# A change to a kernel

A Trainium2 kernel in raw Bass. Each change is traced through the code before it is run; then its result is given, and at the end why.

## The inputs

From the reference program:

~~~python
D_MODEL = 1024
BATCH = 1
SEQ = 512
DEPTH = 1
CHUNK = 64
N_HEADS = 8
HEAD_DIM = 64
D_ATTN = N_HEADS * HEAD_DIM
LEFT_CHUNKS = 8
BAND = (LEFT_CHUNKS + 1) * CHUNK
REL_CLIP = 128
N_REL = 2 * REL_CLIP + 1
D_CONV = D_MODEL // 2
CONV_W = 31
N_BRANCH = 2
D_IN = 2 * D_CONV + 3 * D_ATTN + N_BRANCH * D_MODEL
PEER_HEADS = 8
PEER_NKEYS = 128
PEER_N = PEER_NKEYS * PEER_NKEYS
PEER_DQ = 256
PEER_DH = PEER_DQ // 2
PEER_TOPK = 16
PEER_BLOCK = 128
EPS = 1e-6
NEG_INF = -1e30
kernel_name = 'hybrid_conv_chunkattn_peer_adaln'
_drawn_inputs = setup_inputs
def setup_inputs(seed: int = 0) -> dict:
    key = jax.random.key(seed)
    ks = jax.random.split(key, 24)
    f32 = jnp.float32
    def nrm(k, shape, scale):
        return jax.random.normal(k, shape, f32) * scale
    L, D = DEPTH, D_MODEL
    return {
        'x': nrm(ks[0], (BATCH, SEQ, D), 1.0),
        'c': nrm(ks[1], (BATCH, D), 1.0),
        'w_ada': nrm(ks[2], (L, D, 6 * D), 0.5 * D ** -0.5),
        'b_ada': nrm(ks[3], (L, 6 * D), 0.02),
        'norm1_g': 1.0 + nrm(ks[4], (L, D), 0.1),
        'norm2_g': 1.0 + nrm(ks[5], (L, D), 0.1),
        'w_in': nrm(ks[6], (L, D, D_IN), D ** -0.5),
        'conv_dw': nrm(ks[7], (L, CONV_W, D_CONV), CONV_W ** -0.5),
        'conv_b': nrm(ks[8], (L, D_CONV), 0.02),
        'conv_ln_g': 1.0 + nrm(ks[9], (L, D_CONV), 0.1),
        'conv_ln_b': nrm(ks[10], (L, D_CONV), 0.02),
        'w_conv_out': nrm(ks[11], (L, D_CONV, D), D_CONV ** -0.5),
        'q_norm_g': 1.0 + nrm(ks[12], (L, HEAD_DIM), 0.1),
        'k_norm_g': 1.0 + nrm(ks[13], (L, HEAD_DIM), 0.1),
        'rel_bias': nrm(ks[14], (L, N_HEADS, N_REL), 0.5),
        'w_attn_out': nrm(ks[15], (L, D_ATTN, D), D_ATTN ** -0.5),
        'w_out': nrm(ks[16], (L, D, D), D ** -0.5),
        'peer_wq': nrm(ks[17], (L, D, PEER_HEADS * PEER_DQ), D ** -0.5),
        'peer_keys': nrm(ks[18], (L, PEER_HEADS, 2, PEER_NKEYS, PEER_DH), PEER_DH ** -0.5),
        'peer_u': nrm(ks[19], (L, PEER_N, D), D ** -0.5),
        'peer_v': nrm(ks[20], (L, PEER_N, D), PEER_HEADS ** -0.5),
    }
def setup_inputs(seed=0):
    import zlib
    import numpy as np
    out = dict(_drawn_inputs(seed))
    spreads = {}
    factors = {'b_ada': 4.096,
     'norm1_g': 4.14,
     'norm2_g': 2.697,
     'conv_b': 8.0,
     'conv_ln_g': 4.216,
     'conv_ln_b': 23.077,
     'q_norm_g': 8.0,
     'k_norm_g': 8.0,
     'rel_bias': 4.995}
    for name, (base, spread) in spreads.items():
        noise = np.random.default_rng([zlib.crc32(name.encode()), seed]).standard_normal(out[name].shape)
        drawn = base * np.exp(spread * noise) if base else spread * noise
        out[name] = __import__('jax').numpy.asarray(drawn.astype(out[name].dtype))
    for name, factor in factors.items():
        out[name] = (out[name] * factor).astype(out[name].dtype)
    return out
~~~

## The kernel

This version passes the check below. Parts that the changes do not touch are left out, as marked.

~~~python
from contextlib import ExitStack
import numpy as np
import concourse.bass as bass
from concourse import mybir
ACT = mybir.ActivationFunctionType
ALU = mybir.AluOpType
AX = mybir.AxisListType
F32 = mybir.dt.float32
F32R = mybir.dt.float32r
U32 = mybir.dt.uint32
BF16 = mybir.dt.bfloat16
F16 = mybir.dt.float16
P = 128
T = 512
D = 1024
DC = D // P
TT = T // P
# ... lines 18 to 23 left out
PH = 8
TOPK = 16
NKEY = 128
LOWEST = -3.0e38
MASKED = -1e30
RING = 4
# ... lines 30 to 35 left out
PAR_COLS = _at
GLU0, QK0, V0, MIX0 = 0, 8, 16, 20
GATES_FIRST = 6
MIX = []
# ... lines 40 to 50 left out
TB = 32
# ... lines 52 to 55 left out
assert LAG == 6 and PAIR == 8
ND = T - P
# ... lines 58 to 76 stand in the diff
HB = 8
PARTS = 2
# ... lines 79 to 84 left out
LAP = 4
LAPS = STEPS // LAP
PICKS_LAP = PICKS // LAPS
ROWS = 8
# ... lines 89 to 95 stand in the diff
ADA = 6 * DC
ADA_FIRST = 2 * DC
# ... lines 98 to 104 left out
def block_program(nc, w_front, w_sh, w_ada, c_d, par_d, const_d, selt_d, x_d, toep_d, keys_d, u_d, v_d, u_rows_d, g_d, a_d, x2_d, cond_d, out_d):
    ctx = ExitStack()
    with ctx:
        def sb(name, shape, dt=F32):
            return ctx.enter_context(nc.sbuf_tensor("sb_" + name, shape, dt))
        def sem(name):
            return ctx.enter_context(nc.semaphore(name))
        w_hi = sb("w_hi", [P, RING, 1024], F32R)
# ... lines 113 to 120 stand in the diff
        par = sb("par", [P, PAR_COLS])
        const = sb("const", [P, 5 * P])
# ... lines 123 to 126 left out
        small = sb("small", [P, 160])
        scr = sb("scr", [P, 13952])
        ident = const[:, 0:P]
# ... lines 130 to 135 left out
        def at(off, shape):
            n = int(np.prod(shape))
            v = scr[:, off:off + n]
            if len(shape) == 2:
                return v.rearrange("p (a b) -> p a b", b=shape[1])
            if len(shape) == 3:
                return v.rearrange("p (a b c) -> p a b c", b=shape[1], c=shape[2])
            return v
# ... lines 144 to 181 left out
        ijw = [at(o, [3, P]) for o in (12544, 11008)]
        rank = wat(3456, P).bitcast(BF16).rearrange("p (c k) -> p c k", c=2)
        ranku = wat(3712, 2 * P).bitcast(U32).rearrange("p (c k) -> p c k", c=2)
# ... lines 185 to 193 left out
        rstart, rstart2 = wat(3584, P), wat(3968, P)
# ... lines 195 to 202 left out
        ga = at(11776, [2, ND])
        tiles = [[at((3 * s + k) * 4 * ND, [4 * ND]) for k in range(3)] for s in range(2)]
# ... lines 205 to 211 left out
        idx3 = at(13184, [2, P]).bitcast(U32)
        w3 = at(13440, [P])
        dot8 = at(13568, [2, PICKS_LAP])
# ... lines 215 to 220 stand in the diff
            return rows_b[:, slot, :] if slot < 4 else rows_a[:, slot - 4, :]
        def early_fills(slot):
# ... lines 223 to 232 left out
        bank = [ctx.enter_context(nc.psum_tensor(f"bank{b}", [P, 512], F32)) for b in range(8)]
# ... lines 234 to 237 left out
        UB = bank[4:8]
# ... lines 239 to 258 left out
        old_in = [sem(f"old_in{i}") for i in range(2)]
# ... lines 260 to 262 left out
        gw_out = [sem(f"gw_out{i}") for i in range(2)]
        out_in = [sem(f"out_in{i}") for i in range(2)]
        w_round = sem("w_round")
        w_split = sem("w_split")
        w_used = sem("w_used")
# ... lines 268 to 314 left out
        tk_ok = sem("tk_ok")
        ro_ok = sem("ro_ok")
        te_ok = sem("te_ok")
        ijw_ok = sem("ijw_ok")
        ijt_ok = sem("ijt_ok")
        ijt_cp = sem("ijt_cp")
        hot_ok = sem("hot_ok")
        g_ok = sem("g_ok")
        g_cp = sem("g_cp")
        ge_ok = sem("ge_ok")
# ... lines 325 to 329 left out
        x2_out = sem("x2_out")
# ... lines 331 to 337 left out
        o_sum = sem("o_sum")
        o_cp = [sem(f"o_cp{i}") for i in range(DT)]
# ... lines 340 to 345 stand in the diff
            if n < V0:
                return sq_ok, DC + n - QK0 + 1
            if n < MIX0:
                return v_ok, n - V0 + 1
            if n < WOUT0:
                kind = MIX[n - MIX0]
# ... lines 352 to 355 left out
        def _(sp):
            for i in range(2):
                half = slice(i * DC // 2, (i + 1) * DC // 2)
# ... lines 359 to 388 left out
            with sp.Fori(1, FRONT // RING) as turn:
                for slot in range(RING):
                    load(turn * RING + slot, slot, w_front[bass.ds(turn * RING + slot, 1)]).then_inc(w_in[slot], 16)
            with sp.Fori(0, G_FIRST // RING) as turn:
                for slot in range(RING):
# ... lines 394 to 405 stand in the diff
                if not first:
# ... lines 407 to 416 stand in the diff
                for i in range(2):
                    sp.wait_ge(a_out[i], lap * (16 * LAP // 2) + 16 * LAP // 2)
                sp.dma_start(a_old[s], a_d[bass.ds(lap * LAP, LAP)].rearrange("a p t -> p a t")).then_inc(at_in[s], 16)
            def lap_loads(lap, s, first=False, last=False):
                def unit_load(c, src):
                    slot = (STEP0 + c) % RING
                    load(lap * (3 * LAP) + (STEP0 + c), slot, src).then_inc(w_in[slot], 16)
                for k in range(LAP):
# ... lines 425 to 427 left out
                        old_a(lap + 1, 1 - s, first)
                    if not (last and k == LAP - 1):
# ... lines 430 to 436 stand in the diff
                    if k == (3 if first else 2) and not last:
                        new_g(lap + 1, 1 - s, first)
                    if k == 1 and last:
                        sp.wait_ge(c_mul, 2 * LAP * (LAPS - 1))
                        sp.wait_ge(x2_out, 16)
                        sp.dma_start(xend, x2_d.rearrange("c p t -> p c t")).then_inc(x2_in, 16)
# ... lines 443 to 454 left out
        def _(pool):
# ... lines 456 to 459 left out
            for h in range(HEADS):
# ... lines 461 to 466 left out
                nc.gpsimd.memset(toeps[h % 4][0:CHUNK, T - CHUNK:T], MASKED).then_inc(msk_ok, 1)
            pool.wait_ge(o_ok, HEADS * TT)
            pool.wait_ge(cond_out, 16)
            pool.dma_start(cond2, cond_d.to_broadcast([P, D])).then_inc(cond2_in, 16)
            for n in range(ADA_FIRST, ADA):
                if n >= ADA_FIRST + 2:
                    pool.wait_ge(ada_used, n - 1 - SH_ROW)
# ... lines 474 to 495 stand in the diff
                pool.indirect_dma_start(row(slot), None, v_rows_d if which else u_rows_d,
                                        bass.IndirectOffsetOnAxis(ap=idx3[:, which, k:k + 1], axis=0)
# ... lines 498 to 503 left out
            for step_ in range(STEPS):
                for which in range(2):
                    for k in range(2):
                        pick = 2 * step_ + k + (0 if which else EARLY_DOTS)
                        if pick < PICKS:
# ... lines 509 to 515 stand in the diff
                            n += 1
        def round_unit(act, n, slot):
            act.wait_ge(w_in[slot], 16 * (n // RING + 1) if isinstance(n, int) else n[1])
            nn = n if isinstance(n, int) else n[0]
            if not isinstance(n, int) or n >= RING:
                act.wait_ge(w_used, nn - RING + 1)
            nc.scalar.activation(w_hi[:, slot, :], stage[:, slot, :], ACT.Copy).then_inc(w_round, 1)
        @block.scalar
        def _(act):
# ... lines 525 to 630 left out
            def mix_evac(n):
                kind = MIX[n - MIX0]
# ... lines 633 to 676 left out
            for m in range(DC):
                norm_chunk(m, DC, small[:, 16 + m:17 + m], mod[:, 3 * DC + m:3 * DC + m + 1])
                if m in (5, DC - 1):
                    half = int(m == DC - 1)
                    act.wait_ge(ht_ok, 4 * half + 4)
                    nc.scalar.activation(htok[:, half * 512:half * 512 + 512], XB[half][:, :], ACT.Copy).then_inc(ht_cp, 1)
            def wq_evac(c):
                n = WQ0 + c
                act.wait_ge(w_used, n + 1)
                if c >= 2:
                    act.wait_ge(ks_ok, c - 1)
# ... lines 688 to 693 stand in the diff
                if c >= 1:
# ... lines 695 to 701 left out
            nc.scalar.activation(rank_of.rearrange("p (r c) -> p r c", c=P),
                                 iota16.rearrange("p (r o) -> p r o", o=1).to_broadcast([P, TOPK, P]),
                                 ACT.Copy).then_inc(ro_ok, 1)
            def slab(t, per, b, first=False):
                q = t * per + b
                if not first:
                    k = (b - 1) % 4
# ... lines 709 to 715 stand in the diff
                    act.wait_ge(ge_ok, q)
                    src, dst = ga[:, k % 2, :], a_d[bass.ds(q - 1, 1)].rearrange("a p t -> p (a t)")
                    act.dma_start(dst, src).then_inc(a_out[k % 2], 16)
            def list_copies(tt, pos):
                act.wait_ge(ijt_ok, tt + 1)
                for c in range(3):
                    src = UB[pos][:, c * P:(c + 1) * P]
                    if c < 2:
                        nc.scalar.activation(ijb[:, tt * TURN_BATCHES:(tt + 1) * TURN_BATCHES, c, :],
# ... lines 725 to 734 stand in the diff
                    list_copies(0, (LIST_SLAB + 2) % 4)
# ... lines 736 to 742 stand in the diff
                        s = part % 2
                        if o == 0 and not (first and part < 2):
                            act.wait_ge(gw_out[s], it * (16 * TURN_TOKENS // TB // 2) + 16 * (part // 2))
                        act.wait_ge(g_ok, it * (TURN_TOKENS // 4) + (j + 1))
                        nc.scalar.activation(gb[:, s, :, o:o + 4], bank[j % 4][:, :].rearrange("p (t j) -> p j t", t=4),
                                             ACT.Copy, scale=1.0 / GATE_UNIT).then_inc(g_cp, 1)
# ... lines 749 to 752 left out
            def c_high(idx, pos, unit):
                act.wait_ge(c_mul, idx + 1)
                act.wait_ge(w_used, unit - 3 * LAP + 1)
# ... lines 756 to 762 stand in the diff
                                     ).then_inc(g8_ok, 1)
            c_high(0, 0, STEP0)
            act.wait_ge(row_used, EARLY_DOTS)
            nc.scalar.activation(g3[:, 0:EARLY_DOTS], dot_early, ACT.Gelu).then_inc(g8_ok, AHEAD_LAPS)
            act.wait_ge(a_out[0], 16 * EARLY // 2)
# ... lines 768 to 803 left out
        def _(dve):
            count = {"step": 0}
            def link(ins):
                count["step"] += 1
                ins.then_inc(step, 1)
                dve.wait_ge(step, count["step"])
            def mark(ins):
                count["step"] += 1
                ins.then_inc(step, 1)
                return count["step"]
            def split_unit(n, slot):
                dve.wait_ge(w_round, n + 1)
                nc.vector.tensor_tensor(w_lo[:, slot, :], stage[:, slot, :], w_hi[:, slot, :].bitcast(F32),
                                        ALU.subtract).then_inc(w_split, 1)
# ... lines 818 to 898 left out
            def conv(first, n):
                for k in range(first, min(first + n, CC * TAPS)):
# ... lines 901 to 907 left out
                    else:
                        dve.wait_ge(tap_ok, k - 1)
                        ins = nc.vector.scalar_tensor_tensor(out=y[:, i, :], in0=src, scalar=wt, in1=y[:, i, :],
# ... lines 911 to 1061 left out
            for m in range(DC + 2):
                if m < DC:
                    normal(m)
# ... lines 1065 to 1071 stand in the diff
                for part in range(5):
                    for p in range(2):
# ... lines 1074 to 1089 left out
            def topk_pair(units):
                last = {}
                for u_, (tt, h) in enumerate(units):
                    chains = first_level(tt, h)
                    dve.wait_ge(step, max(chains.values()))
                    for a0, na, nb, off in CAND:
                        a = sv[:, tt, 2 * h, a0:a0 + na].rearrange("p (k o) -> p k o", o=1).to_broadcast([P, na, nb])
                        b = sv[:, tt, 2 * h + 1, 0:nb].rearrange("p (o k) -> p o k", o=1).to_broadcast([P, na, nb])
                        last[u_] = mark(nc.vector.tensor_tensor(cand[:, u_, off:off + na * nb].rearrange(
                            "p (a b) -> p a b", b=nb), a, b, ALU.add))
                for part in range(5):
                    for u_, (tt, h) in enumerate(units):
                        v, ix = top[:, tt, h, :], pos[:, tt, h, :]
                        dve.wait_ge(step, last[u_])
                        if part == 0:
                            ins = nc.vector.max(v[:, 0:8], cand[:, u_, :])
                        elif part == 1:
                            ins = nc.vector.max_index(ix[:, 0:8], v[:, 0:8], cand[:, u_, :])
                        elif part == 2:
                            ins = nc.vector.match_replace(cand2[:, u_, :], v[:, 0:8], cand[:, u_, :], LOWEST)
                        elif part == 3:
                            ins = nc.vector.max(v[:, 8:16], cand2[:, u_, :])
                        else:
                            ins = nc.vector.max_index(ix[:, 8:16], v[:, 8:16], cand2[:, u_, :])
                        last[u_] = mark(ins)
                dve.wait_ge(step, count["step"])
            def below_top(tt):
                link(nc.vector.tensor_copy(small[:, 80 + PH * tt:80 + PH * tt + PH], top[:, tt, :, 0]))
                nc.vector.tensor_tensor(top[:, tt, :, :], top[:, tt, :, :],
                                        small[:, 80 + PH * tt:80 + PH * tt + PH].rearrange(
                                            "p (h o) -> p h o", o=1).to_broadcast([P, PH, TOPK]), ALU.subtract
                                        ).then_inc(tk_ok, 1)
            def indices(tt, piece):
                part, rest = ((0, 0), (0, 1), (0, 2), (0, 3), (1, 2), (1, 3), (2, 2))[piece]
# ... lines 1124 to 1132 left out
                if part == 0 and rest == 1:
# ... lines 1134 to 1137 left out
                    by_pick = rank.rearrange("p c (k h) -> p c h k", h=PH)
                    link(nc.vector.tensor_copy(by_pick[:, 0, :, :], r8.rearrange("p (h k) -> p h k", h=PH)))
                    link(nc.vector.scalar_tensor_tensor(out=rstart, in0=r8, scalar=16.0, in1=rstart, op0=ALU.mult, op1=ALU.min))
# ... lines 1141 to 1148 stand in the diff
                                                 rank_of.rearrange("p (r c) -> p r c", c=P), ALU.is_equal))
                    six = sif.rearrange("p (two r o h) -> p two r o h", two=2, r=TOPK, o=1)[:, part, :, :, :]
# ... lines 1151 to 1197 stand in the diff
                t = wt[:, tt * P:(tt + 1) * P].rearrange("p (n t) -> p n t", t=HB)
                part = [bw[:, tt % 2, :, m, :] for m in range(PARTS)]
                link(nc.vector.tensor_scalar(part[0], t, GATE_UNIT, None, ALU.mult))
# ... lines 1201 to 1203 left out
            def hot_batch(it, n, first):
                s = n % 2
                if not (first and n < 2):
                    dve.wait_ge(g_ok, it * (TURN_TOKENS // 4) + 2 * (n - 1))
# ... lines 1208 to 1233 left out
            def c_low(idx, pos):
                dve.wait_ge(c_hi, idx + 1)
                nc.vector.tensor_tensor(mix_lo[:, pos % C_RING, 0:ND], cf[:, pos % 2, :],
                                        mix_hi[:, pos % C_RING, 0:ND].bitcast(F32), ALU.subtract).then_inc(c_lo, 1)
            def old_product(idx, pos, turns, s, k):
                dve.wait_ge(old_in[s], turns * 16)
                dve.wait_ge(at_in[s], turns * 16)
                c_product(idx, pos, a_old[s][:, k, :], g_old[s][:, :, k, :])
            def new_product(idx, pos, turns, s, k, gelus):
                dve.wait_ge(new_in[s], turns * 16)
# ... lines 1244 to 1261 stand in the diff
                split_unit(FRONT + G_LAST + b + 2, (FRONT + G_LAST + b + 2) % RING)
                if b < EARLY_DOTS:
# ... lines 1264 to 1268 left out
            def lap_ops(j, off, dots=True, last=False):
# ... lines 1270 to 1274 left out
                def add(k):
# ... lines 1276 to 1330 left out
        def _(pe):
# ... lines 1332 to 1338 left out
            def product(out, slot, dcs, rhs_hi, rhs_lo, col0=0, inside=None):
                for i, dc in enumerate(dcs):
                    if inside is not None and i == len(dcs) // 2:
                        inside()
                    w = slice(col0 + dc * P, col0 + (dc + 1) * P)
                    nc.tensor.matmul(out, w_hi[:, slot, w], rhs_hi[:, dc, :], start=(i == 0), stop=False)
                    nc.tensor.matmul(out, w_hi[:, slot, w], rhs_lo[:, dc, :], start=False, stop=False)
                    last = nc.tensor.matmul(out, w_lo[:, slot, w], rhs_hi[:, dc, :], start=False,
                                            stop=(i == len(dcs) - 1))
                return last
# ... lines 1349 to 1520 left out
            def mix_unit(n):
                kind = MIX[n - MIX0]
# ... lines 1523 to 1569 left out
            for m in range(DC + 2):
                if m < DC:
# ... lines 1572 to 1582 stand in the diff
            pe.wait_ge(sc_ok, 2 * PH)
            def slab(t, per, b):
                q = t * per + b
                pe.wait_ge(w_split, q + (FRONT + 1))
                if isinstance(q, int) and q < 4:
# ... lines 1588 to 1599 stand in the diff
                        nc.tensor.matmul(UB[(q + 2) % 4][:, c * P:(c + 1) * P], eights[:, c, r, :], ident16,
                                         start=(r == 0), stop=(r == TOPK // 2 - 1))
                nc.tensor.transpose(UB[(q + 2) % 4][:, 2 * P:3 * P], ijw[tt % 2][:, 2, :], ident).then_inc(ijt_ok, 1)
# ... lines 1603 to 1605 left out
            for q in range(LIST_SLAB // 4 * 4, G_FIRST + 1):
                if q == LIST_SLAB + 2:
                    pe.wait_ge(ijt_cp, 3)
                if q < G_FIRST:
                    slab(0, 4, q)
                if q == LIST_SLAB:
# ... lines 1612 to 1621 stand in the diff
                        if t % 4 == 0 and not (first and j < 4):
                            pe.wait_ge(g_cp, it * (TURN_TOKENS // 4) + (j - 3))
                        if t % HB == 0:
                            pe.wait_ge(hot_ok, it * TURN_BATCHES + n + 1)
# ... lines 1626 to 1630 left out
                        if t % 4 == 3:
                            last.then_inc(g_ok, 1)
            for it in range(G_TURNS):
                g_turn(it, it == 0)
            for q in range(G_LAST, EARLY):
                slab(0, 4, q)
# ... lines 1637 to 1643 stand in the diff
                    out, t = bank[half * DT + tt][:, :], slice(tt * P, (tt + 1) * P)
                    nc.tensor.matmul(out, mix_hi[:, c, t], w_hi[:, slot, w], start=first, stop=False)
# ... lines 1646 to 1650 left out
            def v_slab(n, slot, idx, c, first=False):
                pe.wait_ge(w_split, n + 1)
# ... lines 1653 to 1662 left out
            def last_slabs(n, slots, idx, c):
# ... lines 1664 to 1684 left out
                    turned_tile(m, 2).then_inc(t3_ok, 1)
# ... lines 1686 to 1692 stand in the diff
                    idx, n = lap * (2 * LAP) + 2 * k, lap * (3 * LAP) + (STEP0 + 3 * k)
# ... lines 1694 to 1705 left out
def layouts(i):
# ... lines 1707 to 1719 left out
    for kind in MIX:
# ... lines 1721 to 1724 left out
    par = np.concatenate([cols(w["b_ada"][0]), cols(w["norm1_g"][0]), cols(w["norm2_g"][0]), dw,
                          cols(w["conv_b"][0]), cols(w["conv_ln_g"][0]), cols(w["conv_ln_b"][0]),
                          np.tile(w["q_norm_g"][0], 2)[:, None], np.tile(w["k_norm_g"][0], 2)[:, None]], axis=1)
    const = np.zeros((P, 5 * P), np.float32)
    const[:, 0:P] = np.eye(P)
    const[:, P:2 * P] = np.arange(P)
    for part in range(2):
        const[0:64, 2 * P + 32 * part + 6] = 1.0
# ... lines 1733 to 1738 stand in the diff
            r = 64 * (m % 2) + 32 * part + m // 2 * 2
# ... lines 1740 to 1752 left out
def kernel(**inputs):
    import concourse.bacc as bacc
    from concourse.bass_utils import run_bass_kernel_spmd
# ... lines 1756 to 1762 stand in the diff
    cond_d = nc.dram_tensor("cond_scratch", (1, D), F32, kind="Internal").ap()
    block_program(nc, *aps, g_d, a_d, x2_d, cond_d, out_d)
    r = run_bass_kernel_spmd(nc, [{f"{k}_dram": a for k, a in arrays.items()}], core_ids=[0])
    return np.ascontiguousarray(r.results[0]["out_dram"].reshape(1, D, T).transpose(0, 2, 1))
~~~

## The check

Each version is built for the chip and then run in the instruction-level simulator with its race detector on. The run must end, and the outputs must be finite and agree with the reference within bounds. A version can fail by a data race, a semaphore race, a deadlock, NaN or inf, wrong values, a read of memory that it has not written, or a refusal by the build. The simulator fills memory that was never written with NaN and refuses most reads of bytes that still belong to an earlier tile.

## Change 1, to the kernel above

~~~diff
--- before.py
+++ after.py
@@ -58,19 +58,31 @@
 DT = ND // P
 GT = DT
 PICKS = PH * TOPK
+NS = 32
+NU = ND - NS
+GROUPS = P // NS
+SPICKS = PICKS // GROUPS
+ST = DT - 1
+ORDER = (ST, 0, 1, GT)
+LISTS_BEFORE = {ST: 0, 0: 0, 1: 1, GT: 2}
+S_ROWS = 6
 EARLY = 64
 STEPS = SLABS - EARLY
 CAND = ((0, 1, 16, 0), (1, 3, 8, 16), (4, 12, 4, 40))
 CANDS = 88
-EXP_SLAB = 15
+EXP_SLAB = 20
+EXP_FIRST = 8
 POOL_SLABS = 16
-LIST_SLAB = 18
-LIST_UNIT = 9
-PIECE_UNITS = (0, 1, 3, 4, 6, 7, 8)
-G_FIRST = 20
-G_UNITS = 12
+POOL_PARTS = 4
+LIST_SLAB = 22
+LIST_UNIT = 13
+PIECE_UNITS = ((1, 3, 5, 7, 9, 11, 12), (6, 8, 9, 10, 11, 13, 14))
+G_FIRST = 24
+G_UNITS = 16
 TURN_TOKENS = 4 * TB
-G_TURNS = ND // TURN_TOKENS
+G_TURNS = DT - 1
+DOT_UNITS = 22
+WEIGHT_UNIT = 26
 G_LAST = G_FIRST + G_TURNS * G_UNITS
 POOL_FIRST, POOL_LAST = WQ0 + 2, FRONT + POOL_SLABS
 assert G_LAST <= EARLY - 8 and G_UNITS % RING == 0
@@ -89,7 +101,7 @@
 AHEAD_LAPS = 1
 EARLY_DOTS = AHEAD_LAPS * PICKS_LAP
 DOT_LAPS = LAPS - AHEAD_LAPS
-assert TURN_TOKENS == P and G_FIRST + 2 == POOL_SLABS + 6
+assert TURN_TOKENS == P and G_FIRST + 2 == POOL_SLABS + 10
 EARLY_ROWS = (1, 2, 3)
 assert DOT_LAPS % 2 == 1
 C_RING = 8
@@ -113,8 +125,10 @@
         w_lo = sb("w_lo", [P, RING, 1024], F32R)
         act_hi = sb("act_hi", [P, DC, T], F32R)
         act_lo = sb("act_lo", [P, DC, T], F32R)
+        mix_at = nc.sbuf_base
         mix_hi = sb("mix_hi", [P, DC, T], F32R)
         mix_lo = sb("mix_lo", [P, DC, T], F32R)
+        spare = nc.alloc_sbuf_tensor_at("sb_spare", [P, 2 * DC * T], F32, offset=mix_at)
         stage = sb("stage", [P, RING, 1024])
         x = sb("x", [P, DC, T])
         wide = sb("wide", [P, DC, T])
@@ -215,6 +229,15 @@
         w8 = at(13584, [PICKS_LAP])
         dot_early = at(13592, [EARLY_DOTS])
         g3 = at(13696, [P])
+        s_row = [spare[:, k * D:(k + 1) * D] for k in range(S_ROWS)]
+        s_h = spare[:, 6144:6144 + D]
+        m_list = spare[:, 7168:7168 + 3 * PICKS].rearrange("p (c k) -> p c k", c=3)
+        s_list = spare[:, 7552:7552 + 3 * SPICKS].rearrange("p (c k) -> p c k", c=3)
+        s_dot = spare[:, 7648:7648 + SPICKS]
+        s_gelu = spare[:, 7680:7680 + SPICKS]
+        s_w = spare[:, 7712:7712 + SPICKS]
+        zeros = at(4096, [4 * P])
+        place = const[:, 3 * P + 16:3 * P + 17]
         xend = at(0, [DC, T])
         oend = at(3 * 4 * ND, [DT, 1024])
         def row(slot):
@@ -340,6 +363,19 @@
         i2_ok = sem("i2_ok")
         t3_ok = sem("t3_ok")
         fin_ok = sem("fin_ok")
+        gz_ok = sem("gz_ok")
+        gz_in = sem("gz_in")
+        one_ok = sem("one_ok")
+        ht2_ok = sem("ht2_ok")
+        hs_cp = sem("hs_cp")
+        st_ok = sem("st_ok")
+        sl_in = sem("sl_in")
+        d_out = sem("d_out")
+        s_out = sem("s_out")
+        sg_in = [sem(f"sg_in{i}") for i in range(S_ROWS)]
+        s_used = sem("s_used")
+        sd_ok = sem("sd_ok")
+        sw_ok = sem("sw_ok")
         def sums_read(n):
             if n < QK0:
                 return (sig_ok if n % 2 == 0 else u_ok), n // 2 + 1
@@ -394,12 +430,12 @@
                     load(turn * RING + (FRONT + slot), slot, u_d[bass.ds(turn * RING + slot, 1)]).then_inc(w_in[slot], 16)
             def gate_write(part):
                 sp.wait_ge(g_cp, (part + 1) * (TB // 4))
-                sp.dma_start(g_d[:, :, part:part + 1, :].rearrange("a p n m -> p a (n m)"),
+                sp.dma_start(g_d[:, :, part:part + 1, :].rearrange("p a n m -> p a (n m)"),
                              gb[:, part % 2, :, :].rearrange("p (a b) t -> p a (b t)", b=4)).then_inc(gw_out[part % 2], 16)
             for q in range(G_FIRST, EARLY):
                 load(FRONT + q, q % RING, u_d[q:q + 1]).then_inc(w_in[q % RING], 16)
                 part, rest = divmod(q - 6 - G_FIRST, G_UNITS * TB // TURN_TOKENS)
-                if q >= G_FIRST + 6 and rest == 2 and part < ND // TB:
+                if q >= G_FIRST + 6 and rest == 2 and part < G_TURNS * TURN_TOKENS // TB:
                     gate_write(part)
             load(FUSED, FUSED % RING, u_d[EARLY:EARLY + 1]).then_inc(w_in[FUSED % RING], 16)
             def tile_free(lap, first):
@@ -407,10 +443,10 @@
                     sp.wait_ge(c_mul, lap * (2 * LAP) - 2 * LAP)
             def old_g(lap, s, first=False):
                 tile_free(lap, first)
-                sp.dma_start(tiles[s][0], g_d[bass.ds(lap, 1)].rearrange("a p n m -> p (a n m)")).then_inc(old_in[s], 16)
+                sp.dma_start(tiles[s][0], g_d[:, bass.ds(lap, 1)].rearrange("p a n m -> p (a n m)")).then_inc(old_in[s], 16)
             def new_g(lap, s, first=False):
                 tile_free(lap, first)
-                sp.dma_start(tiles[s][1], g_d[bass.ds(lap + EARLY // LAP, 1)].rearrange("a p n m -> p (a n m)")
+                sp.dma_start(tiles[s][1], g_d[:, bass.ds(lap + EARLY // LAP, 1)].rearrange("p a n m -> p (a n m)")
                              ).then_inc(new_in[s], 16)
             def old_a(lap, s, first=False):
                 tile_free(lap, first)
@@ -430,7 +466,9 @@
                         unit_load(3 * k + 1, u_d[bass.ds(lap * LAP + (EARLY + 1 + k), 1)])
                     if first and k == 0:
                         for i in range(2):
-                            sp.wait_ge(gw_out[i], 16 * ND // TB // 2)
+                            sp.wait_ge(gw_out[i], 16 * G_TURNS * TURN_TOKENS // TB // 2)
+                        sp.wait_ge(d_out, 16 * PICKS)
+                        sp.wait_ge(s_out, 16 * SPICKS)
                         old_g(0, 0, True)
                         old_a(0, 0, True)
                         new_g(0, 0, True)
@@ -474,22 +512,67 @@
                 pool.dma_start(ada2[:, n % 2, :], w_ada[n - SH_ROW]).then_inc(ada2_in[n % 2], 16)
             pool.wait_ge(m_ok, DC)
             pool.dma_start(keys[:, :, :], keys_d).then_inc(keys_in, 16)
+            nc.gpsimd.memset(zeros, 0.0).then_inc(gz_ok, 1)
+            pool.wait_ge(gz_ok, 1)
+            for k in range(4):
+                pool.dma_start(g_d[:, 8 * k:8 * k + 8, 4 * ST:4 * DT, :].rearrange("p a n m -> p a (n m)"),
+                               zeros.rearrange("p (o m) -> p o m", o=1).to_broadcast([P, 8, 4 * P])).then_inc(gz_in, 16)
             def split_unit(n, slot):
                 pool.wait_ge(w_round, n + 1)
                 if isinstance(n, int):
                     pool.wait_ge(w_split, n)
                 else:
                     pool.nop(nofuse=True)
-                nc.gpsimd.tensor_tensor(w_lo[:, slot, :], stage[:, slot, :], w_hi[:, slot, :].bitcast(F32),
-                                        ALU.subtract).then_inc(w_split, 1)
+                for k in range(POOL_PARTS):
+                    part = slice(k * D // POOL_PARTS, (k + 1) * D // POOL_PARTS)
+                    last = nc.gpsimd.tensor_tensor(w_lo[:, slot, part], stage[:, slot, part], w_hi[:, slot, part].bitcast(F32),
+                                                   ALU.subtract)
+                last.then_inc(w_split, 1)
             for n in range(POOL_FIRST, WQ0 + 4):
                 split_unit(n, n % RING)
             pool.wait_ge(a_pre, 2 * DC)
             pool.dma_start(x2_d.rearrange("c p t -> p c t"), x[:, :, :]).then_inc(x2_out, 16)
+            nc.gpsimd.memset(ga[:, :, NU:ND], 1.0).then_inc(one_ok, 1)
             with pool.Fori(WQ0 // RING + 1, POOL_LAST // RING) as turn:
                 for slot in range(RING):
                     split_unit(turn * RING + slot, slot)
             pool.wait_ge(x2_out, 16)
+            g_flat = g_d.rearrange("p a n m -> (p a n m)").rearrange("(r o) -> r o", o=1)
+            def dense_add(h, r):
+                k = r * PH + h
+                pool.indirect_dma_start(g_flat, bass.IndirectOffsetOnAxis(ap=m_list.bitcast(U32)[0:P - NS, 1, k:k + 1], axis=0),
+                                        m_list[0:P - NS, 2, k:k + 1], None, compute_op=ALU.add).then_inc(d_out, 16)
+            def sparse_add(h, r):
+                k = r * PH + h
+                pool.indirect_dma_start(g_flat, bass.IndirectOffsetOnAxis(ap=s_list.bitcast(U32)[:, 1, k:k + 1], axis=0),
+                                        s_w[:, k:k + 1], None, compute_op=ALU.add).then_inc(s_out, 16)
+            def sparse_gather(k):
+                if k >= S_ROWS:
+                    pool.wait_ge(s_used, k - S_ROWS + 1)
+                pool.indirect_dma_start(s_row[k % S_ROWS], None, u_rows_d,
+                                        bass.IndirectOffsetOnAxis(ap=s_list.bitcast(U32)[:, 0, k:k + 1], axis=0)
+                                        ).then_inc(sg_in[k % S_ROWS], 16)
+            pool.wait_ge(st_ok, 1)
+            for g in range(GROUPS):
+                pool.dma_start(s_list[g * NS:(g + 1) * NS, :, :],
+                               m_list[P - NS:P, :, g * SPICKS:(g + 1) * SPICKS]).then_inc(sl_in, 16)
+            pool.wait_ge(gz_in, 64)
+            for h in range(PH):
+                if h:
+                    if h == 1:
+                        pool.wait_ge(sl_in, 16 * GROUPS)
+                    for k in range((h - 1) * 5, min(h * 5, SPICKS)):
+                        sparse_gather(k)
+                    pool.wait_ge(d_out, 16 * TOPK * h)
+                for r in range(TOPK):
+                    dense_add(h, r)
+            assert (PH - 1) * 5 >= SPICKS
+            pool.wait_ge(sw_ok, 1)
+            for h in range(PH):
+                if h:
+                    pool.wait_ge(s_out, 16 * SPICKS // PH * h)
+                for r in range(SPICKS // PH):
+                    sparse_add(h, r)
             pool.wait_ge(idx_ok, 1)
             v_rows_d = v_d.rearrange("j i d -> (j i) d")
             def gather(slot, which, k):
@@ -509,7 +592,7 @@
                             if n >= ROWS:
                                 pool.wait_ge(row_used, EARLY_DOTS + n - ROWS + 1)
                             elif n == 0:
-                                pool.wait_ge(g_ok, ND // 4)
+                                pool.wait_ge(g_ok, G_TURNS * P // 4)
                             elif n == 1:
                                 pool.wait_ge(row_used, EARLY_DOTS)
                             gather(n % ROWS, which, pick)
@@ -688,6 +771,8 @@
                 nc.scalar.activation(qf[:, c % 2, :], UB[n % 4][:, :], ACT.Copy).then_inc(qf_ok, 1)
             def ks_evac(c):
                 act.wait_ge(ks_ok, c + 1)
+                if c == 0:
+                    act.wait_ge(gz_in, 64)
                 nc.scalar.activation(scores[:, :, c, :], XB[c % 2][:, :].rearrange("p (t k) -> p t k", t=TT),
                                      ACT.Copy).then_inc(sc_ok, 1)
             for c in range(2 * PH):
@@ -709,7 +794,7 @@
                     act.wait_ge(w_used, q + FRONT)
                     if not isinstance(q, int) or q >= 3:
                         act.wait_ge(a_out[k % 2], (t * (per // 2) + (b - 1) // 2) * 16)
-                    nc.scalar.activation(ga[:, k % 2, :], UB[k][:, 0:ND], ACT.Gelu).then_inc(ge_ok, 1)
+                    nc.scalar.activation(ga[:, k % 2, 0:NU], UB[k][:, 0:NU], ACT.Gelu).then_inc(ge_ok, 1)
                 turns = t * (per // 4) + (FRONT // RING + 1 + (b + 3) // 4)
                 round_unit(act, (q + (FRONT + 3), turns * 16), (b + 3) % RING)
                 if not first:
@@ -725,10 +810,11 @@
                                              src.rearrange("p (n t) -> p n t", t=HB), ACT.Copy).then_inc(ijt_cp, 1)
                     else:
                         nc.scalar.activation(wt[:, tt * P:(tt + 1) * P], src, ACT.Copy).then_inc(ijt_cp, 1)
+            act.wait_ge(one_ok, 1)
             for q in range(G_FIRST):
                 slab(0, 4, q, q == 0)
-                for tt in range(TT if q == EXP_SLAB else 0):
-                    act.wait_ge(tk_ok, tt + 1)
+                for tt in ORDER[:1] if q == EXP_FIRST else ORDER[1:] if q == EXP_SLAB else ():
+                    act.wait_ge(tk_ok, ORDER.index(tt) + 1)
                     v = top[:, tt, :, :].rearrange("p h k -> p (h k)")
                     nc.scalar.activation(v, v, ACT.Exp).then_inc(te_ok, 1)
                 if q - 1 == LIST_SLAB:
@@ -736,7 +822,10 @@
             def g_turn(it, first):
                 for b in range(G_UNITS):
                     slab(it, G_UNITS, G_FIRST + b)
-                    if b == LIST_UNIT + 1 and it + 1 < DT:
+                    if it * G_UNITS + b == WEIGHT_UNIT - 1:
+                        act.wait_ge(s_used, SPICKS)
+                        nc.scalar.activation(s_gelu, s_dot, ACT.Gelu).then_inc(sd_ok, 1)
+                    if b == LIST_UNIT + 1 and it + 1 < G_TURNS:
                         list_copies(it + 1, (G_FIRST + LIST_UNIT + 2) % 4)
                     for j in [2 * n + k for n in share(TURN_BATCHES, b) for k in range(2)]:
                         part, o = divmod(4 * j, TB)
@@ -756,7 +845,7 @@
                 nc.scalar.activation(mix_hi[:, pos % C_RING, 0:ND], cf[:, pos % 2, :], ACT.Copy).then_inc(c_hi, 1)
             def gelu_new(q, par, unit):
                 act.wait_ge(w_used, unit + 1)
-                nc.scalar.activation(ga[:, par, :], bank[6 + par][:, 0:ND], ACT.Gelu).then_inc(ge_ok, 1)
+                nc.scalar.activation(ga[:, par, 0:NU], bank[6 + par][:, 0:NU], ACT.Gelu).then_inc(ge_ok, 1)
             def gelu_dots(lap, par):
                 act.wait_ge(row_used, lap_used(lap) + (2 * PICKS_LAP - 2))
                 nc.scalar.activation(g3[:, bass.ds(lap * PICKS_LAP + EARLY_DOTS, PICKS_LAP)], dot8[:, par, :], ACT.Gelu
@@ -1065,7 +1154,7 @@
                 if m >= 2:
                     lo_part(act_lo[:, m - 2, :], wide[:, m - 2, :], act_hi[:, m - 2, :])
             def first_level(tt, h):
-                if h == 0 and tt == 0:
+                if h == 0 and tt == ORDER[0]:
                     dve.wait_ge(a_lo, lo)
                 dve.wait_ge(sc_ok, 2 * h + 2)
                 last = {}
@@ -1141,8 +1230,8 @@
                     link(nc.vector.tensor_tensor(rstart, rstart, rstart2, ALU.min))
                     link(nc.vector.tensor_tensor(by_pick[:, 1, :, :], rp.rearrange("p (h k) -> p h k", h=PH),
                                                  rstart.rearrange("p (h k) -> p h k", h=PH), ALU.subtract))
-                    if tt >= 2:
-                        dve.wait_ge(ijt_ok, tt - 1)
+                    if LISTS_BEFORE[tt]:
+                        dve.wait_ge(ijt_ok, LISTS_BEFORE[tt])
                 if part < 2 and rest == 2:
                     link(nc.vector.tensor_tensor(rank_eq.rearrange("p (r c) -> p r c", c=P),
                                                  rank[:, part:part + 1, :].to_broadcast([P, TOPK, P]),
@@ -1151,47 +1240,69 @@
                     by_head = rank_eq.rearrange("p (r k h) -> p r k h", r=TOPK, k=TOPK)
                     link(nc.vector.tensor_tensor(by_head, by_head, six.to_broadcast([P, TOPK, TOPK, PH]), ALU.mult))
                 if part < 2 and rest == 3:
-                    if tt >= 1 and part == 0:
-                        dve.wait_ge(ijt_ok, tt)
+                    if LISTS_BEFORE[tt] and part == 0:
+                        dve.wait_ge(ijt_ok, LISTS_BEFORE[tt])
                     sums = eights[:, part, :, :].rearrange("p r k -> p (r k)")
                     link(nc.vector.tensor_tensor(sums, rank_eq[:, 0:8 * P], rank_eq[:, 8 * P:16 * P], ALU.add))
-                    if tt == GT:
+                    if tt in (ST, GT):
                         for n in (4, 2):
                             link(nc.vector.tensor_tensor(sums[:, 0:n * P], sums[:, 0:n * P],
                                                          sums[:, n * P:2 * n * P], ALU.add))
                         link(nc.vector.tensor_tensor(ijw[tt % 2][:, part, :], sums[:, 0:P], sums[:, P:2 * P], ALU.add))
                 if part == 2:
-                    dve.wait_ge(te_ok, tt + 1)
+                    dve.wait_ge(te_ok, ORDER.index(tt) + 1)
                     e = top[:, tt, :, :]
                     link(nc.vector.tensor_reduce(small[:, 64:72], e, AX.X, ALU.add))
                     link(nc.vector.reciprocal(small[:, 72:80], small[:, 64:72]))
                     nc.vector.tensor_tensor(ijw[tt % 2][:, 2, :].rearrange("p (k h) -> p h k", h=PH), e,
                                             small[:, 72:80].rearrange("p (h o) -> p h o", o=1).to_broadcast(
                                                 [P, PH, TOPK]), ALU.mult).then_inc(ijw_ok, 1)
-                    dve.wait_ge(ijw_ok, tt + 1)
+                    dve.wait_ge(ijw_ok, ORDER.index(tt) + 1)
+                    i3, j3 = ijw[tt % 2][:, 0, :], ijw[tt % 2][:, 1, :]
+                    if tt == ST:
+                        link(nc.vector.tensor_copy(ranku[:, 0, :], j3))
+                        mark(nc.vector.scalar_tensor_tensor(out=m_list.bitcast(U32)[:, 0, :], in0=i3, scalar=float(NKEY),
+                                                            in1=j3, op0=ALU.mult, op1=ALU.add))
+                        link(nc.vector.tensor_scalar(ranku[:, 1, :], ranku[:, 0, :], 2, None, ALU.logical_shift_right))
+                        mark(nc.vector.tensor_scalar(rstart, j3, float(TB), place, ALU.mult, ALU.add))
+                        link(nc.vector.tensor_copy(rstart2, ranku[:, 1, :]))
+                        link(nc.vector.scalar_tensor_tensor(out=rstart, in0=rstart2, scalar=float(4 * ND - 4 * TB),
+                                                            in1=rstart, op0=ALU.mult, op1=ALU.add))
+                        mark(nc.vector.scalar_tensor_tensor(out=m_list.bitcast(U32)[:, 1, :], in0=i3, scalar=float(NKEY * ND),
+                                                            in1=rstart, op0=ALU.mult, op1=ALU.add))
+                        link(nc.vector.tensor_copy(m_list[:, 2, :], ijw[tt % 2][:, 2, :]))
+                        nc.vector.memset(small[:, 60:61], 0.0).then_inc(st_ok, 1)
                     if tt == GT:
-                        i3, j3 = ijw[tt % 2][:, 0, :], ijw[tt % 2][:, 1, :]
                         mark(nc.vector.scalar_tensor_tensor(out=idx3[:, 0, :], in0=i3, scalar=float(NKEY),
                                                             in1=j3, op0=ALU.mult, op1=ALU.add))
                         mark(nc.vector.scalar_tensor_tensor(out=idx3[:, 1, :], in0=j3, scalar=float(NKEY),
                                                             in1=i3, op0=ALU.mult, op1=ALU.add))
                         link(nc.vector.tensor_copy(w3, ijw[tt % 2][:, 2, :]))
                         nc.vector.memset(small[:, 61:62], 0.0).then_inc(idx_ok, 1)
+            for half in range(2):
+                dve.wait_ge(ht2_ok, DC // 2 * (half + 1))
+                nc.vector.tensor_copy(s_h[:, half * 512:half * 512 + 512], UB[2 + half][:, :]).then_inc(hs_cp, 1)
             for h in range(PH):
-                topk_pair([(0, h), (1, h)])
+                topk_pair([(ST, h), (0, h)])
                 if h % 2:
-                    topk_pair([(2, h - 1), (2, h)])
+                    topk_pair([(1, h - 1), (1, h)])
+            below_top(ST)
+            dve.wait_ge(ro_ok, 1)
+            dve.wait_ge(x2_out, 16)
+            for piece in range(7):
+                indices(ST, piece)
+            dve.wait_ge(w_split, POOL_LAST)
             for h in range(0, PH, 2):
                 topk_pair([(GT, h), (GT, h + 1)])
-            for tt in range(TT):
+                for n in (POOL_LAST + h, POOL_LAST + h + 1):
+                    split_unit(n, n % RING)
+            for tt in ORDER[1:]:
                 below_top(tt)
-            dve.wait_ge(ro_ok, 1)
-            dve.wait_ge(w_split, POOL_LAST)
-            dve.wait_ge(x2_out, 16)
             link(nc.vector.tensor_copy(ident16, ident))
             for piece in range(7):
-                if piece % 2 == 0:
-                    split_unit(POOL_LAST + piece // 2, (POOL_LAST + piece // 2) % RING)
+                if piece in (2, 5):
+                    n = POOL_LAST + PH + (piece == 5)
+                    split_unit(n, n % RING)
                 indices(0, piece)
             def weight_parts(tt):
                 dve.wait_ge(ijt_cp, 3 * tt + 3)
@@ -1244,18 +1355,30 @@
                 dve.wait_ge(ge_ok, gelus)
                 c_product(idx, pos, ga[:, k % 2, :], g_new[s][:, :, k, :])
             dve.wait_ge(ht_cp, 2)
+            dve.wait_ge(hs_cp, 2)
             def early_dot(g):
                 dot(EARLY_ROWS[g % 3], g // 3 + 1, dot_early[:, g:g + 1])
+            def sparse_dot(k):
+                dve.wait_ge(sg_in[k % S_ROWS], 16 * (k // S_ROWS + 1))
+                nc.vector.tensor_tensor_reduce(s_row[k % S_ROWS], s_row[k % S_ROWS], s_h, 1.0, 0.0, ALU.mult, ALU.add,
+                                               s_dot[:, k:k + 1]).then_inc(s_used, 1)
+            def sparse_weights():
+                dve.wait_ge(sd_ok, 1)
+                dve.wait_ge(sl_in, 16 * GROUPS)
+                nc.vector.tensor_tensor(s_w, s_list[:, 2, :], s_gelu, ALU.mult).then_inc(sw_ok, 1)
             def g_turn(it, first):
                 weight_parts(it)
                 for b in range(G_UNITS):
                     split_unit(it * G_UNITS + (FRONT + G_FIRST + b + 2), (FRONT + G_FIRST + b + 2) % RING)
                     for n in share(TURN_BATCHES, b):
                         hot_batch(it, n, first)
-                    if b in PIECE_UNITS:
-                        indices(it + 1, PIECE_UNITS.index(b))
-            for n in (4, 5):
-                split_unit(POOL_LAST + n, (POOL_LAST + n) % RING)
+                    u_ = it * G_UNITS + b
+                    for k in range(min(u_ * SPICKS // DOT_UNITS, SPICKS), min((u_ + 1) * SPICKS // DOT_UNITS, SPICKS)):
+                        sparse_dot(k)
+                    if u_ == WEIGHT_UNIT:
+                        sparse_weights()
+                    if b in PIECE_UNITS[it]:
+                        indices((1, GT)[it], PIECE_UNITS[it].index(b))
             for it in range(G_TURNS):
                 g_turn(it, it == 0)
             for b in range(EARLY - G_LAST):
@@ -1572,11 +1695,17 @@
                     pe.wait_ge(a_pre, DC + m + 1)
                     nc.tensor.transpose(XB[m // 4][:, m % 4 * P:(m % 4 + 1) * P], wide[:, m, GT * P:(GT + 1) * P],
                                         ident).then_inc(ht_ok, 1)
+                    for g in range(GROUPS):
+                        last = nc.tensor.matmul(UB[2 + m // 4][g * NS:(g + 1) * NS, m % 4 * P:(m % 4 + 1) * P],
+                                                wide[:, m, NU:ND], ident, start=True, stop=True)
+                    last.then_inc(ht2_ok, 1)
                 if m >= 2:
                     chunk(WQ0, 2, m - 2, h2_lo)
             pe.wait_ge(keys_in, 16)
             key_scores(0)
             for c in range(2, 2 * PH):
+                if c == 2:
+                    pe.wait_ge(hs_cp, 2)
                 unit(WQ0 + c)
                 key_scores(c - 1)
             key_scores(2 * PH - 1)
@@ -1588,12 +1717,12 @@
                     pe.wait_ge(*sums_read(FRONT - 4 + q))
                 else:
                     pe.wait_ge(ge_ok, q - 3)
-                product(UB[b % 4][:, 0:ND], b % RING, range(DC), act_hi[:, :, 0:ND], act_lo[:, :, 0:ND]
+                product(UB[b % 4][:, 0:NU], b % RING, range(DC), act_hi[:, :, 0:NU], act_lo[:, :, 0:NU]
                         ).then_inc(w_used, 1)
             for q in range(4):
                 slab(0, 4, q)
             def lists(tt, q):
-                pe.wait_ge(ijw_ok, tt + 1)
+                pe.wait_ge(ijw_ok, ORDER.index(tt) + 1)
                 pe.wait_ge(ge_ok, q - 1)
                 for c in range(2):
                     for r in range(TOPK // 2):
@@ -1612,10 +1741,10 @@
                     lists(0, q)
             def g_turn(it, first):
                 for b in range(G_UNITS):
-                    if b == LIST_UNIT + 2 and it + 1 < DT:
+                    if b == LIST_UNIT + 2 and it + 1 < G_TURNS:
                         pe.wait_ge(ijt_cp, 3 * it + 6)
                     slab(it, G_UNITS, G_FIRST + b)
-                    if b == LIST_UNIT and it + 1 < DT:
+                    if b == LIST_UNIT and it + 1 < G_TURNS:
                         lists(it + 1, it * G_UNITS + G_FIRST + b)
                     for t in [n * HB + k for n in share(TURN_BATCHES, b) for k in range(HB)]:
                         j, n = t // 4, t // HB
@@ -1637,7 +1766,7 @@
             def new_slab(n, slot, par, gelus):
                 pe.wait_ge(w_split, n + 1)
                 pe.wait_ge(ge_ok, gelus)
-                product(bank[6 + par][:, 0:ND], slot, range(DC), act_hi[:, :, 0:ND], act_lo[:, :, 0:ND]).then_inc(w_used, 1)
+                product(bank[6 + par][:, 0:NU], slot, range(DC), act_hi[:, :, 0:NU], act_lo[:, :, 0:NU]).then_inc(w_used, 1)
             def v_half(slot, c, half, first=False, final=False):
                 w = slice(half * 512, half * 512 + 512)
                 for tt in range(DT):
@@ -1686,7 +1815,7 @@
                 for m in range(DC // 2 + 2, DC):
                     turned_out(m)
             new_slab(FUSED, FUSED % RING, 0, EARLY - 1)
-            pe.wait_ge(g_cp, ND // 4)
+            pe.wait_ge(g_cp, G_TURNS * P // 4)
             def lap_ops(j, off, first=False, last=False):
                 lap = j * 2 + off
                 for k in range(LAP):
@@ -1733,6 +1862,7 @@
         const[64:128, 2 * P + 32 * part + 7] = 1.0
     const[:, 3 * P:3 * P + 16] = np.arange(16)
     const[:, 4 * P:5 * P] = -np.arange(P)
+    const[:, 3 * P + 16] = ST * 4 * P + np.arange(P) // TB * P + np.arange(P) % TB
     selt = np.zeros((P, 8 * P), np.float32)
     for m in range(8):
         for part in range(2):
@@ -1756,7 +1886,7 @@
     arrays = layouts(inputs)
     nc = bacc.Bacc("TRN2", target_bir_lowering=False, num_devices=1)
     aps = [nc.dram_tensor(f"{k}_dram", a.shape, F32, kind="ExternalInput").ap() for k, a in arrays.items()]
-    g_d = nc.dram_tensor("g_scratch", (NKEY // 4, P, ND // TB, 4 * TB), F32, kind="Internal").ap()
+    g_d = nc.dram_tensor("g_scratch", (P, NKEY // 4, ND // TB, 4 * TB), F32, kind="Internal").ap()
     a_d = nc.dram_tensor("a_scratch", (EARLY, P, ND), F32, kind="Internal").ap()
     x2_d = nc.dram_tensor("x2_scratch", (DC, P, T), F32, kind="Internal").ap()
     out_d = nc.dram_tensor("out_dram", (DC, P, T), F32, kind="ExternalOutput").ap()
~~~

### Trace

1. Hunks in order.
 - Constants: ND=384, DT=GT=3, NS=32, NU=352, ST=2, ORDER=(2,0,1,3), G_FIRST 24, G_UNITS 16, G_TURNS 2, new exp, list and piece units.
 - SBUF: `spare` laid over mix_hi/mix_lo, with s_row, s_h, m_list, s_list, s_dot, s_gelu, s_w; `zeros` in scr 4096..4608; `place` in const column 400.
 - Thirteen new semaphore names (18 semaphores).
 - SP: g_d indexed partition first, new waits on d_out and s_out.
 - Pool: zero fill of g_d, split in four parts, ones into ga, scatter-adds, sparse gathers.
 - ACT: gelu on 0:NU, exp order, s_gelu.
 - DVE: s_h copies, ST lists, moved splits, sparse dots.
 - PE: ht2 matmuls into UB[2], UB[3]; products on 0:NU.
 - Host: g_scratch shape and `place`.

2. g_d address. Shape (128,32,12,128): strides 49152, 1536, 128, 1. An element is i*49152 + (j//4)*1536 + n*128 + (j%4)*32 + t%32. The code forms j*32+place, then adds (j>>2)*(4*384-128), then i*128*384. j*32 is (j//4)*128+(j%4)*32, so the sum gives 1536 per j//4. place is 2*512 + (p//32)*128 + p%32, so n runs 8..11. The largest value is below 6291456, under 2^24, hence exact in fp32. The immediate plus [P,1] fp32 scalar is legal. Column 400 sits just after `np.arange(16)`, and the printed host lines put nothing else there.

3. ST list order. `link` on ranku[:,0], `mark` m_list, `link` the shift, `mark` rstart, `link` rstart2: each link waits for the whole step count. rank (3456..3584), rstart (3584..3712), ranku (3712..3968) and rstart2 (3968..4096) do not overlap. st_ok follows the last link.

4. Do scatter-adds lose additions? The DMA page of the Trainium skill says duplicates in one accumulate, or two accumulates in flight on the same bytes, lose one. Within one dense DMA each partition is another token. Within a head the 16 picks are distinct experts. Between heads stands `pool.wait_ge(d_out, 16 * TOPK * h)`, equal to everything issued so far. Sparse column k in group g is pick 32g+k, whose head is k%8; `k = r * PH + h` keeps one head, so again distinct. The last dense head may overlap the first sparse adds, but those hold tokens 0..95 against 96..127. The zero fill covers n 8..11 and is awaited by `gz_in, 64`. Gate writes cover parts 0..7. No shared element remains.

5. Sparse path values. s_h partition g*32+t holds token 352+t through four matmuls at output partitions 0, 32, 64, 96, which are legal column tiles. The column is m*128+channel, as in htok. s_list has the same partition layout. ga[:, :, 352:384] stays 1.0, since ACT now writes 0:NU, so c becomes w*gelu(dot). `one_ok` is waited before slab 0.

6. Are UB[2] and UB[3] free? FRONT is a multiple of 4, so WQ0 is as well, and chunks 0 and 1 go to UB[0], UB[1]. The c=2 unit, first into UB[2], sits behind `hs_cp, 2`. DVE reads UB[2] at ht2_ok 4, when m=0..3 are complete and m≥4 writes UB[3]. Earlier contents went into the x that a_pre normalises. No bank conflict.

7. spare aliasing. The products on PE that read mix_hi/mix_lo precede ht2 in program order, so s_h comes after their reads; s_row and m_list come after st_ok. The next writer of mix_hi is c_high(0), behind c_mul 1, behind old_in, behind SP's `d_out 2048` and `s_out 512`. Layout: 6*1024=6144, s_h to 7168, m_list to 7552, s_list to 7648, end 7744 of 8192. Whether `nc.sbuf_base` is exactly mix_hi's offset rests on the builder.

8. Deadlock, start. Pool splits through FRONT+15; the last needs ACT slab 12. ACT stops at q=8 for tk_ok 1, given by DVE with no Pool wait before it. te_ok 1 then frees indices(ST). DVE splits FRONT+16..23 beside GT pairs; FRONT+23 is rounded in slab 20, before the exp at q=20 waits for tk_ok 2..4. FRONT+24 is rounded in slab 21 and FRONT+25 in slab 22; pieces 2 and 5 split them. PE lists(0) after slab 22 wait for ijw_ok 2; ACT copies after slab 23, PE waits for ijt_cp 3 at q=24. UB[(22+2)%4]=UB[0] on both sides. The chain closes.

9. Turns. First trip, it=0,b=0: the split is FRONT+26, the next in sequence. Middle: indices(1) ends at b=12, lists(1) at b=13 into UB[3], copies at b=14, `ijt_cp 6` before slab 39, also UB[3]. Turn 1: indices(GT) waits for ijt_ok 2 and ends at b=14. gate_write parts fall at q=32,36,...,60, eight of them; part 0 needs g_cp 8. If `share` gives one batch per unit (its body is left out), this comes near unit 27, with loads issued through 32. g_ok and g_cp total 64, matching `G_TURNS * P // 4`. After G_LAST=56 eight slabs remain, as before.

10. ijw buffers: ST and 0 share ijw[0], but ST's is read only by DVE, and the links order it. 1 and GT share ijw[1]; GT waits for ijt_ok 2. eights for 1 wait for ijt_ok 1 through LISTS_BEFORE.

11. Sparse gathers. Ranges 0..4, 5..9, ..., 30..31 cover 32. Gather 6 needs s_used 1; DVE dots run in units 0..21, ending at 32. No wait there needs Pool's later work. ACT gelus after unit 25, DVE multiplies in unit 26, sw_ok frees the adds, then idx_ok. Each sg_in has one DMA in flight, because reuse waits on s_used.

12. Pool's four-part split: the increment is on the last part. Each Q7 core does its own partitions in order, and the last instruction completes only when all eight have; earlier parts belong to the same cores. The skill's warning concerns reads across cores, absent here.

13. indices(ST) now runs before the GT top-k. Could rank_eq, eights or sif lie over scores or cand? Their addresses are left out. The visible rank buffers are in `wide`, and ro_ok and x2_out moved ahead with the block. Likewise, what else uses scr 4096..4608 at m_ok, and ga at a_pre, is unseen; ks_evac's `gz_in, 64` shows the scores overlap guarded.

14. SP reads: `g_d[:, bass.ds(lap,1)]` gives 1536 contiguous elements per partition, the tile size. gw_out waits are 16*256/32/2=64, four parts each.

15. Weighing: no printed line gives a fault. The riskiest access is the accumulating scatter into g_d, closed by the per-head d_out/s_out waits and SP's full-count waits before old_g. What remains is the unseen scratch addresses, the builder's treatment of the overlaid tensor and the detector's view of overlapping scatters. The forecast is a pass.

Verdict before the run: it passes the check (chance of passing: 73 in 100).

### Result

The version passed the check. It also gave the right result on a Trainium2 chip.

## Why change 1 passed

A near version deadlocked:

~~~text
DeadlockException: Deadlock detected!
simulate(): machine quiescent with 20 timeline(s) still parked — deadlock:
  core 0 I-10372: parked on SemWait { wait: SyncWait { sync_type: semaphore, id: 201, ant_name: Some("ijw_ok"), wait_mode: sem_ge_imm, wait_value: Some(2), wait_reg: None }, receive_overhead_ns: 12 }
  core 0 I-188: parked on SemWait { wait: SyncWait { sync_type: semaphore, id: 149, ant_name: Some("w_split"), wait_mode: sem_ge_imm, wait_value: Some(92), wait_reg: None }, receive_overhead_ns: 0 }
[cut]
~~~

From that version to this one:

~~~diff
--- before.py
+++ after.py
@@ -71,5 +71,5 @@
 CAND = ((0, 1, 16, 0), (1, 3, 8, 16), (4, 12, 4, 40))
 CANDS = 88
-EXP_SLAB = 19
+EXP_SLAB = 20
 EXP_FIRST = 8
 POOL_SLABS = 16
~~~

The tightest place is the meeting of ACT's late exp with DVE's unit splits. In `slab(0, 4, q)` ACT rounds unit FRONT+q+3. Only afterwards does it stop at `EXP_SLAB` for `tk_ok` 2 to 4. Before DVE gives `tk_ok` 2 in `for tt in ORDER[1:]`, its GT loop splits POOL_LAST+h and POOL_LAST+h+1 for h = 0, 2, 4, 6, which is FRONT+16 to FRONT+23. The last split waits for `w_round` FRONT+24. Slab 20 gives that increment, so `EXP_SLAB = 20` lets ACT round the unit first.

The near version sets 19. ACT has then rounded only through FRONT+22 and waits for `tk_ok` 2, while DVE waits for that rounding: a cycle. The message fits. `w_split` stands at FRONT+23, enough for PE's slab 22. PE then likely is the one parked in `lists(0, 22)` on `ijw_ok` 2. The other parked wait, `w_split` 92, is likely FRONT+24, wanted before a stage slot is reloaded; FRONT's value and the body of `load` are not printed. The message cut names neither ACT nor DVE. The rule comes from the code: the rounding that a split needs must come before ACT's wait on work that follows the split.

The trace in hindsight. Step 8 decided it: it set "FRONT+23 is rounded in slab 20" against the exp at q=20, the exact margin of one slab that the near version loses. One clause of step 7 is false: it puts `m_list` after `st_ok`, but DVE writes `m_list` in `indices(ST)` before the memset that increments `st_ok`, and only the `s_row` gathers and Pool's reads of `m_list` come after it. This does no harm, because DVE writes `m_list` after its `ht2_ok` waits, just as it writes `s_h`. Step 15 ranked the scatter into g_d as riskiest and did not mention this margin. Step 6 guessed at what UB[2] and UB[3] held earlier. Step 7 left the base of `spare` to the builder and rested on the unseen body of `mix_unit`, step 9 on the body of `share`, and step 13 on unseen scratch addresses. The simulator pass and the right chip result settle these doubts for this build and these inputs. They are not a proof for every timing on the chip.

To carry over. When a change moves an engine's blocking wait or the other engine's splits between slabs, list the last unit rounded before that wait and the last unit that must be split before its release; the first must not be smaller.
